# A change to a kernel

A Trainium2 kernel in Tile. Each change is traced through the code before it is run; then its result is given, and at the end why.

## The inputs

From the reference program:

~~~python
D_MODEL = 2048
BATCH = 1
SEQ = 512
DEPTH = 1
N_META = 16
CONV_K = 4
GDN_HEADS = 8
GDN_DK = 128
GDN_DV = 128
GDN_CHUNK = 64
GLA_HEADS = 4
GLA_DK = 128
GLA_DV = 256
GLA_CHUNK = 16
GLA_GATE_RANK = 16
GLA_GATE_NORMALIZER = 16.0
GDN_QK = GDN_HEADS * GDN_DK
GDN_V = GDN_HEADS * GDN_DV
GLA_QK = GLA_HEADS * GLA_DK
GLA_V = GLA_HEADS * GLA_DV
MIX_WIDTH = GDN_V + GLA_V
D_FF = -(-8 * D_MODEL // (3 * 256)) * 256
IN_SPLITS = (2 * GDN_QK + GDN_V, GDN_V, GDN_HEADS, GDN_HEADS, GLA_QK, GLA_QK, GLA_V, GLA_V, GLA_GATE_RANK)
D_IN = sum(IN_SPLITS)
IN_OFFSETS = tuple(int(i) for i in np.cumsum(IN_SPLITS)[:-1])
NORM_EPS = 1e-6
kernel_name = "hybrid_gdn_gla_meta_block"
_first_inputs = setup_inputs
_narrow_inputs = setup_inputs
~~~

The reference program's inputs, by name, type and shape:

~~~text
x: float32 [1, 512, 2048]
meta_tokens: float32 [16, 2048]
attn_norm_w: float32 [1, 2048]
w_in: float32 [1, 2048, 7200]
gdn_conv_w: float32 [1, 4, 3072]
gdn_a_log: float32 [1, 8]
gdn_dt_bias: float32 [1, 8]
gdn_norm_w: float32 [1, 128]
gla_gate_w2: float32 [1, 16, 512]
gla_gate_b: float32 [1, 512]
gla_norm_w: float32 [1, 256]
w_out: float32 [1, 2048, 2048]
ffn_norm_w: float32 [1, 2048]
w_gate: float32 [1, 2048, 5632]
w_up: float32 [1, 2048, 5632]
w_down: float32 [1, 5632, 2048]
final_norm_w: float32 [2048]
~~~

## The kernel

This version passes the check below. Parts that the changes do not touch are left out, as marked.

~~~python
import math
from contextlib import ExitStack
import concourse.bass as bass
import concourse.tile as tile
from concourse import mybir
from concourse.masks import make_identity
from concourse._compat import with_exitstack
F32 = mybir.dt.float32
F32R = mybir.dt.float32r
I32 = mybir.dt.int32
AF = mybir.ActivationFunctionType
ALU = mybir.AluOpType
AX = mybir.AxisListType.X
PSUM = bass.MemoryType.PSUM
DRAM = bass.MemoryType.DRAM
P = 128
D = 2048
KT = D // P
NM = 16
T = 512
NT = T // P
L = NM + T
HL = L // 2
DFF = 5632
EPS = 1e-6
GH, DK = 8, 128
LH = 4
O_Q, O_K, O_V, O_Z, O_A = 0, 1024, 2048, 3072, 4096
O_LQ, O_LK, O_LV, O_LR, O_LO = 4112, 4624, 5136, 6160, 7184
NCH = 5
AR = 21
TB = 11
RAW = 2
WB = 3
DMA_NS = (500, 3500)
SEM_NS = 200
WARM = 9
ORDER = "q0 k0 a0 v0 q1 k1 v1 q2 k2 v2 q3 k3 v3 Q0 V0 V1 Q1 V2 V3 z0 z1 z2 z3 R0 R1 R2 R3"
ZC = 1
EAGER = 1
LATE = 3
SPARE = 2
LIM = 6500
SP_CONV = 2
SP_GLA = 2
SQ = 1
SG = 1
INV = 2
PTB = 8
UB = 3
T4 = 2
N2S = 24
KBLK = (12, 12, 10, 6, 4)
CS = [NM] + [P] * 4
CO = [0] + [NM + P * i for i in range(4)]
class Clock:
    now = 0.0
    last = None
    dma = 0.0
    chain = 0.0
class Paced:
    def __init__(self, eng, clock, fixed, rate):
        self.eng, self.clock, self.fixed, self.rate = eng, clock, fixed, rate
        self.end = 0.0
    def __getattr__(self, name):
        f, ck = getattr(self.eng, name), self.clock
        def issue(*args, **kw):
            out = kw.get("out", args[0] if args else None)
            if name == "dma_start":
                ck.dma = max(ck.dma + DMA_NS[0], ck.chain + DMA_NS[1])
            elif self.rate is None:
                n = math.prod(out.shape[1:])
                cost = n / 2.4 * (1 if kw.get("rhs", out).dtype == F32R else 4) + 4
                ck.now += cost
                ck.chain = max(ck.chain, ck.now) + SEM_NS
# ... lines 76 to 87 left out
):
    nc = tc.nc
    clock = Clock()
    V, A, G, PE, SP = (Paced(*a) for a in (
        (nc.vector, clock, 80, 0.96), (nc.scalar, clock, 170, 1.4), (nc.gpsimd, clock, 200, 0.8),
        (nc.tensor, clock, 0, None), (nc.sync, clock, 0, 1.0)))
    mm = PE.matmul
    LN_EXP = "natural_log_exp_and_others"
    def pool(stack, name, **kw):
        return stack.enter_context(tc.tile_pool(name=name, bufs=kw.pop("bufs", 1), **kw))
    const = pool(ctx, "const")
    wp = pool(ctx, "wp")
    psD = pool(ctx, "psD", bufs=4, space=PSUM)
    psM = pool(ctx, "psM", bufs=4, space=PSUM)
    dram = pool(ctx, "dram", bufs=2, space=DRAM)
    sMx, sAr, sNB, sNA = ExitStack(), ExitStack(), ExitStack(), ExitStack()
    mx = pool(sMx, "mx")
# ... lines 105 to 107 left out
    def pd(name):
        return psD.tile([P, 512], F32, name=name, tag="d")
    def pm(name):
        return psM.tile([P, 512], F32, name=name, tag="m")
    live, promised = [0], [0]
    def ta(name, w=L):
        live[0] += 1
        return ar.tile([P, 536], F32, name=name, tag="a")[:, 0:w]
    def tb(name, dt=F32):
        return mx.tile([P, 2, P], dt, name=name, tag="b", bufs=TB)
    def two(ap):
        return ap.rearrange("p (h c) -> p h c", h=2)
    def flat(ap):
        return ap.rearrange("p a b -> p (a b)")
    tasks = []
    def tick():
        for t in list(tasks):
            if max(V.end, A.end) > clock.now + LIM:
                break
            if t[1] <= clock.now:
                step(t)
        clock.chain = clock.now
    def step(t):
        clock.chain = clock.now
        clock.dma = 0.0
        t[1] = math.inf
        try:
            t[1] = (next(t[0]) or 0) + max(clock.chain, clock.dma)
        except StopIteration:
            tasks.remove(t)
    def spawn(gen):
        tasks.append([gen, 0])
    def drain():
        while tasks:
            clock.now += 500
            tick()
    def need(ok):
        stop = clock.now + 1e6
        while not ok():
            assert clock.now < stop
            clock.now += 200
            tick()
    hooks = []
    flags = set()
    def until(f):
        while f not in flags:
            yield
    def free(n):
        live[0] -= n
    def room(n, spare):
        while live[0] + n > AR - spare:
            yield
    def room_now(n):
        promised[0] -= n
        need(lambda: live[0] + n <= AR)
    held = {}
    def acquire(tag, n=1):
        while held.get(tag, 0) >= n:
            yield
        held[tag] = held.get(tag, 0) + 1
    def release(tag):
        held[tag] -= 1
    granules = []
    state = {"dma": 0, "split": 0}
    def grow(i):
        while len(granules) <= i and jobs:
            next_job()
    def fetch(i, eng=A):
        grow(i)
        while state["dma"] <= min(i, len(granules) - 1):
            g = granules[state["dma"]]
            g["raw"] = wp.tile([P, g["kk"], g["cols"]], F32, name="raw", tag="raw", bufs=RAW)
            for ap, c in g["loads"]:
                eng.dma_start(out=g["raw"][:, :, c:c + ap.shape[-1]], in_=ap)
            state["dma"] += 1
    def split(i):
        grow(i)
        while state["split"] <= min(i, len(granules) - 1):
            fetch(state["split"])
            g = granules[state["split"]]
            state["split"] += 1
            raw = g.pop("raw")
            if "split" in g:
                g["w"] = g["split"](raw)
                continue
            last_split()
            h = wp.tile([P, g["kk"], g["cols"]], F32R, name="wh", tag="wh", bufs=WB)
            l = wp.tile([P, g["kk"], g["cols"]], F32R, name="wl", tag="wl", bufs=WB)
            A.copy(out=h, in_=raw)
            V.tensor_tensor(out=l, in0=raw, in1=h.bitcast(F32), op=ALU.subtract)
            g["w"] = (h, l)
    def run_granules(a, b):
        for i in range(a, b):
            g = granules[i]
            split(i + WB - 2)
            fetch(i + WB + RAW - 2)
            for n, u in enumerate(g["units"]):
                u(*g["w"])
                clock.chain = clock.now
                if n == (5 if hooks else 0):
                    split(i + WB - 1)
                if hooks:
                    hooks.pop(0)()
                else:
                    tick()
            split(i + WB - 1)
            g.pop("w", None)
            if g["after"]:
                g["after"]()
    A.preload_act_table_set(LN_EXP)
    ident = const.tile([P, P], F32, name="ident")
    make_identity(nc, ident)
    onesR = const.tile([P, P], F32R, name="onesR")
    ones = onesR.bitcast(F32)
    one_c = const.tile([P, 1], F32, name="one_c")
    V.memset(one_c, 1.0)
    V.tensor_copy(out=onesR, in_=one_c.to_broadcast([P, P]))
    eps_c = const.tile([P, 1], F32, name="eps_c")
    V.memset(eps_c, EPS)
    eps_q = const.tile([P, 1], F32, name="eps_q")
    V.memset(eps_q, EPS * DK)
    colA = const.tile([P, P], F32, name="colA")
    colB = const.tile([P, 8], F32, name="colB")
    rowsA, rowsB = mx.tile([P, P], F32, name="rowsA"), tb("rowsB")
    rowsB = flat(rowsB)[:, 0:P]
    mt = [mx.tile([P, 4, 2, P], F32, name="nt", tag="nt", bufs=2).rearrange("p a b c -> p (a b c)") for _ in range(2)]
    A.dma_start(out=rowsA[96:112], in_=attn_w.rearrange("o (r c) -> (o r) c", c=P))
    A.dma_start(out=rowsA[112:128], in_=ffn_w.rearrange("o (r c) -> (o r) c", c=P))
    A.dma_start(out=rowsA[0:96], in_=conv_w.rearrange("o i (t c) -> (o i t) c", c=P))
    for g in range(2):
        A.dma_start(out=mt[g][0:NM], in_=meta[:, 1024 * g:1024 * g + 1024])
# ... lines 239 to 241 left out
    tri = mx.tile([P, P], F32, name="tri")
    suR = mx.tile([P, P], F32R, name="suR")
    su = suR.bitcast(F32)
    hi64 = mx.tile([P, 1], F32, name="hi64")
    rowm = mx.tile([P, NCH], F32, name="rowm")
    bd32 = mx.tile([P, P], F32, name="bd32")
    lm = {s: mx.tile([P, 64], F32, name=f"lm{s}") for s in (1, 2, 4, 8, 16, 32, 64)}
    alog_b = mx.tile([P, GH], F32, name="alog_b")
    dtb_b = mx.tile([P, GH], F32, name="dtb_b")
    z64 = mx.tile([P, 2, P], F32, name="z64")
    z128 = mx.tile([P, 2, P], F32, name="z128")
    idd = dram.tile([33, 32], F32, name="idd", tag="idd", bufs=1)
    ntms = [mx.tile([32, 2, 32], F32, name=f"ntm{i}") for i in range(2)]
# ... lines 255 to 266 left out
        def blocks(dst, step, w):
            n, m = dst.shape[1:]
            G.affine_select(out=dst, in_=ones[:, 0:n * m].rearrange("p (n m) -> p n m", m=m),
                            pattern=[[-step, n], [0, m]], compare_op=ALU.is_ge, fill=0.0, base=0, channel_multiplier=1)
            G.affine_select(out=dst, in_=dst, pattern=[[step, n], [0, m]], compare_op=ALU.is_ge, fill=0.0,
                            base=w - 1, channel_multiplier=-1)
# ... lines 273 to 278 left out
        SP.dma_start(out=rowsB[0:1], in_=gdn_w)
        SP.dma_start(out=rowsB[1:3], in_=gla_w.rearrange("o (r c) -> (o r) c", c=P))
        SP.dma_start(out=rowsB[3:7], in_=gate_b.rearrange("o (r c) -> (o r) c", c=P))
        SP.dma_start(out=alog_b, in_=a_log[0].partition_broadcast(P))
        SP.dma_start(out=dtb_b, in_=dt_bias[0].partition_broadcast(P))
        SP.dma_start(out=idd[0:32, :], in_=ident[0:32, 0:32])
        SP.dma_start(out=idd[32:33, :], in_=ident[64:65, 0:32])
# ... lines 286 to 288 left out
        V.tensor_copy(out=colB, in_=cps[:, 0:8])
        flags.add("consts")
    def rstd_of(dst, ssq, n):
        A.activation(out=dst, in_=ssq, func=AF.Ln, bias=eps_c[0:ssq.shape[0]], scale=1.0 / n)
        A.activation(out=dst, in_=dst, func=AF.Exp, scale=-0.5)
    def row_bcast(*jobs):
        for _, cols, dg in jobs:
            n, t = cols.shape
            V.tensor_tensor(out=dg[0:n, 0:t * n].rearrange("p (t n) -> p t n", n=n),
                            in0=ident[0:n, None, 0:n].to_broadcast([n, t, n]),
                            in1=cols.unsqueeze(2).to_broadcast([n, t, n]), op=ALU.mult)
        yield
        for dst, cols, dg in jobs:
            n, t = cols.shape
            ps = pm("rb")
            mm(out=ps[:, 0:t * n], lhsT=ones[0:n, :], rhs=dg[0:n, 0:t * n], start=True, stop=True)
            V.tensor_copy(out=dst, in_=ps[:, 0:t * n])
    nA = [npA.tile([P, 8, L], F32R, name=f"nA{i}") for i in range(2)]
    nB = [npB.tile([P, 8, L], F32R, name=f"nB{i}") for i in range(2)]
    def nk(k):
        return [(nA if k < 8 else nB)[i][:, k % 8, :] for i in range(2)]
    R1 = const.tile([P, L], F32, name="R1")
    xv = x.rearrange("b (t p) d -> p (b t) d", p=P)
    ssq = const.tile([P, NT, 4], F32, name="ssq")
    ssm4 = const.tile([NM, 4], F32, name="ssm4")
    ssm = const.tile([NM, 1], F32, name="ssm")
    rs4 = const.tile([P, NT], F32, name="rs4")
    xq = [[ta(f"x{g}_{t}", 512) for t in range(NT)] for g in range(4)]
    def load_x(g):
        for t in range(NT):
            SP.dma_start(out=xq[g][t], in_=xv[:, t, 512 * g:512 * g + 512])
    def n_meta():
        mps = pm("mps")
        for k in range(KT):
            PE.transpose(out=mps[:, NM * k:NM * k + NM], in_=mt[k // 8][0:NM, P * (k % 8):P * (k % 8) + P],
                         identity=ident[0:NM, 0:NM])
        mtmp = flat(tb("mtmp")).rearrange("p (k c) -> p k c", c=NM)
        V.tensor_tensor(out=mtmp, in0=mps[:, 0:256].rearrange("p (k c) -> p k c", c=NM),
                        in1=aw.unsqueeze(2).to_broadcast([P, KT, NM]), op=ALU.mult)
        for i, n in enumerate((nA, nB)):
            A.copy(out=n[0][:, :, 0:NM], in_=mtmp[:, 8 * i:8 * i + 8, :])
            V.tensor_tensor(out=n[1][:, :, 0:NM], in0=mtmp[:, 8 * i:8 * i + 8, :],
                            in1=n[0][:, :, 0:NM].bitcast(F32), op=ALU.subtract)
    n_done = [0]
    def n_tile(k):
        ps = pm("xT")
        for t in range(NT):
            PE.transpose(out=ps[:, P * t:P * t + P], in_=xq[k // 4][t][:, P * (k % 4):P * (k % 4) + P],
                         identity=ident)
        h, l = nk(k)
        A.activation(out=h[:, NM:L], in_=ps, func=AF.Copy, scale=aw[:, k:k + 1])
        V.scalar_tensor_tensor(out=l[:, NM:L], in0=ps, scalar=aw[:, k:k + 1], in1=h[:, NM:L].bitcast(F32),
                               op0=ALU.mult, op1=ALU.subtract)
        n_done[0] = k + 1
    def junk():
        return mx.tile([P, L], F32, name="sg1", tag="sg1", bufs=SG)[:, 0:512]
    def x_sq(g, t):
        A.activation(out=junk(), in_=xq[g][t], func=AF.Square, accum_out=ssq[:, t, g:g + 1])
    def m_sq(g):
        A.activation(out=junk()[0:NM], in_=mt[g // 2][0:NM, 512 * (g % 2):512 * (g % 2) + 512], func=AF.Square,
                     accum_out=ssm4[:, g:g + 1])
    def t_norm():
        V.tensor_reduce(out=rs4, in_=ssq, axis=AX, op=ALU.add)
        V.tensor_reduce(out=ssm, in_=ssm4, axis=AX, op=ALU.add)
        rstd_of(rs4, rs4, D)
        rstd_of(ssm, ssm, D)
        yield
        yield from row_bcast((R1[:, 0:NM], ssm, mx.tile([P, L], F32, name="dg", tag="sg1", bufs=SG)),
                             (R1[:, NM:L], rs4, mx.tile([P, L], F32, name="dg", tag="sq", bufs=SQ)))
        flags.add("R1")
    w_in_v = w_in[0].rearrange("(k p) c -> p k c", p=P)
    def job(loads, evac, full=True, cols=256, mw=P, kk=4, after=None, mid=None, begin=None, hv=None):
        nct = max(1, cols // P)
        hv = hv or ([(0, HL), (HL, L)] if full else [(NM, L)])
        bank = {}
        def unit(ct, k, i):
            def f(wh, wl):
                if k == 0:
                    if ct == 0 and begin:
                        begin()
                    bank[ct] = [pd("dn") for _ in hv]
                w_h, w_l = (w[:, i, mw * ct:mw * ct + mw] for w in (wh, wl))
                need(lambda: k < n_done[0])
                n_h, n_l = nk(k)
                for lhs, mov, pi in ((w_h, n_h, 0), (w_h, n_l, 1), (w_l, n_h, 2)):
                    for hi, (a, b) in enumerate(hv):
                        mm(out=bank[ct][hi][0:mw, 0:b - a], lhsT=lhs, rhs=mov[:, a:b],
                           start=(k == 0 and pi == 0), stop=(k == KT - 1 and pi == 2))
                if k == KT - 1:
                    need(lambda: "R1" in flags)
                    for hi, (a, b) in enumerate(hv):
                        evac(ct, bank[ct][hi][0:mw, 0:b - a], a, b)
            return f
# ... lines 382 to 386 left out
    def r1_evac(dst):
        def ev(ct, ps, a, b):
            V.tensor_tensor(out=dst[ct][:, a:b], in0=ps, in1=R1[0:ps.shape[0], a:b], op=ALU.mult)
        return ev
    tokc = mx.tile([P, NCH, 32], F32, name="tokc")
    gT = mx.tile([P, NCH, GH], F32, name="gT")
    gTH = mx.tile([P, NCH, GH], F32R, name="gTH")
    gTL = mx.tile([P, NCH, GH], F32R, name="gTL")
    bT = mx.tile([P, NCH, GH], F32, name="bT")
    t1 = mx.tile([P, NCH, GH], F32, name="t1")
    t2 = mx.tile([P, NCH, GH], F32, name="t2")
    nea = mx.tile([P, GH], F32, name="nea")
    exg = mx.tile([P, 3, NCH, GH], F32, name="exg")
    neg_egc = mx.tile([P, NCH, GH], F32, name="neg_egc")
    abT = mx.tile([64, L], F32, name="abT")
    def ab_job():
        hv = [(0, HL), (HL, L)]
        bank = []
        def split_ab(raw):
            w = wp.tile([P, 8, 64], F32R, name="wab", tag="wh", bufs=WB)
            A.copy(out=w[:, :, 0:32], in_=raw)
            V.tensor_tensor(out=w[:, :, 32:64], in0=raw, in1=w[:, :, 0:32].bitcast(F32), op=ALU.subtract)
            return (w,)
        def unit(k):
            def f(w):
                if k == 0:
                    bank.extend(pd("dn") for _ in hv)
                n_h, n_l = nk(k)
                for rows, mov, first in ((32, n_l, False), (64, n_h, False)) if k else ((64, n_h, True), (32, n_l, False)):
                    for ps, (a, b) in zip(bank, hv):
                        mm(out=ps[0:rows, 0:HL], lhsT=w[:, k % 8, 0:rows], rhs=mov[:, a:b], start=first,
                           stop=(k == KT - 1 and rows == 64))
                if k == KT - 1:
                    for ps, (a, b) in zip(bank, hv):
                        V.tensor_tensor(out=abT[:, a:b], in0=ps[0:64, 0:HL], in1=R1[0:64, a:b], op=ALU.mult)
                    spawn(t_ab())
            return f
# ... lines 424 to 430 left out
        ps = pm("abt")
# ... lines 432 to 435 left out
        V.tensor_copy(out=tokc[0:NM, 0, :], in_=halves[0:NM, 0, 0:32])
        V.tensor_copy(out=tokc[:, 1:NCH, :], in_=halves[:, 1:NCH, 0:32])
        V.tensor_tensor(out=tokc[0:NM, 0, :], in0=tokc[0:NM, 0, :], in1=halves[0:NM, 0, 32:64], op=ALU.add)
        V.tensor_tensor(out=tokc[:, 1:NCH, :], in0=tokc[:, 1:NCH, :], in1=halves[:, 1:NCH, 32:64], op=ALU.add)
        bc = lambda ap: ap[:, None, :].to_broadcast([P, NCH, GH])
        V.tensor_tensor(out=t1, in0=tokc[:, :, 16:24], in1=bc(dtb_b), op=ALU.add)
        yield
        A.activation(out=t2, in_=t1, func=AF.Abs)
        A.activation(out=t2, in_=t2, func=AF.Exp, scale=-1.0)
        A.activation(out=t2, in_=t2, func=AF.Ln, bias=one_c)
        A.activation(out=nea, in_=alog_b, func=AF.Exp)
        A.activation(out=bT, in_=tokc[:, :, 24:32], func=AF.Exp, scale=-1.0)
        yield
        V.scalar_tensor_tensor(out=t1, in0=t1, scalar=0.0, in1=t2, op0=ALU.max, op1=ALU.add)
        V.scalar_tensor_tensor(out=t1, in0=t1, scalar=-1.0, in1=bc(nea), op0=ALU.mult, op1=ALU.mult)
        V.tensor_tensor(out=gT, in0=t1, in1=rowm.unsqueeze(2).to_broadcast([P, NCH, GH]), op=ALU.mult)
        V.tensor_scalar(out=bT, in0=bT, scalar1=1.0, scalar2=None, op0=ALU.add)
        V.reciprocal(out=bT, in_=bT)
        V.tensor_copy(out=gTH, in_=gT)
        V.tensor_tensor(out=gTL, in0=gT, in1=gTH.bitcast(F32), op=ALU.subtract)
        yield
        ps = pm("gc")
        for i, m in enumerate((tri, su, ones)):
            mm(out=ps[:, 40 * i:40 * i + 40], lhsT=m, rhs=flat(gT), start=True, stop=True)
        A.activation(out=exg.rearrange("p i c h -> p (i c h)"), in_=ps[:, 0:120], func=AF.Exp)
        V.tensor_scalar(out=neg_egc, in0=exg[:, 0], scalar1=-1.0, scalar2=None, op0=ALU.mult)
        flags.add("ab")
    OM = [None] * 16
    mixd = dram.tile([KT, P, T], F32, name="mixd", tag="mixd", bufs=1)
    def sigmoid(dst, src):
        A.activation(out=dst, in_=src, func=AF.Exp, scale=-1.0)
        A.activation(out=dst, in_=dst, func=AF.Ln, bias=one_c)
        A.activation(out=dst, in_=dst, func=AF.Exp, scale=-1.0)
    def t_silu(t, w):
        yield from acquire("sg1", SG)
        sg = mx.tile([P, L], F32, name="sg1", tag="sg1", bufs=SG)[:, 0:w]
        sigmoid(sg, t)
        yield
        V.tensor_tensor(out=t, in0=t, in1=sg, op=ALU.mult)
        release("sg1")
    def squares(t, w):
        sH = mx.tile([P, L], F32R, name="sqH", tag="sqH", bufs=SQ)[:, 0:w]
        sL = mx.tile([P, L], F32R, name="sqL", tag="sqL", bufs=SQ)[:, 0:w]
        sq = mx.tile([P, L], F32, name="sq", tag="sq", bufs=SQ)[:, 0:w]
        A.activation(out=sq, in_=t, func=AF.Square)
        A.copy(out=sH, in_=sq)
        V.tensor_tensor(out=sL, in0=sq, in1=sH.bitcast(F32), op=ALU.subtract)
        return sq, (sH, sL)
    pres = {}
    def gdn_job(j, gi):
        def begin():
            room_now(2)
            pres[j, gi] = [ta("pre", L + 3) for _ in range(2)]
            for p_ in pres[j, gi]:
                G.memset(p_[:, 0:3], 0.0)
        def ev(ct, ps, a, b):
            V.tensor_tensor(out=pres[j, gi][ct][:, 3 + a:3 + b], in0=ps, in1=R1[:, a:b], op=ALU.mult)
        hv = ((NM - 4, 270), (270, L)) if gi == 0 else None
        job([((O_Q, O_K, O_V)[gi] + 256 * j, 256, 0)], ev, begin=begin, hv=hv,
            after=lambda: flags.add(("pre", j, gi)))
# ... lines 496 to 504 left out
        A.activation(out=acc, in_=pre[:, o:L], func=AF.Copy, scale=colA[:, t:t + 1])
# ... lines 506 to 531 left out
    def blk(ap, odd):
        return ap.rearrange("p h (a b c) -> p h a b c", a=2, b=2)[:, :, :, odd, :]
    def t_pair(j):
# ... lines 535 to 544 left out
        dn = dram.tile([34, 32, 32], F32, name="dn", tag="dn")
        dy = dram.tile([34, 33, 32], F32, name="dy", tag="dy")
        yield from acquire("nt", 2)
        nt = mx.tile([P, 4, 2, P], F32, name="nt", tag="nt", bufs=2)
        ntm = ntms[j % 2]
        PTs = []
        def decays(c):
            n = CS[c]
            g2 = []
            for gx in (gTH, gTL):
                t = tb("g2", F32R)
                G.tensor_tensor(out=t[0:n, :, 0:n], in0=tri[0:n, None, 0:n].to_broadcast([n, 2, n]),
                                in1=gx[0:n, c, hs:hs + 2].bitcast(F32).unsqueeze(2).to_broadcast([n, 2, n]),
                                op=ALU.mult)
                g2.append(t)
            return g2
        g2 = decays(0)
        yield
        for c in range(NCH):
# ... lines 564 to 595 left out
            if c > 0:
                pt = mx.tile([P, 2, P], F32, name="pt", tag="pt", bufs=PTB)
# ... lines 598 to 610 left out
        bl = mx.tile([102, 32, 32], F32, name="bl", tag="bl")
        y = mx.tile([102, 11, 32], F32, name="y", tag="y")
        tmp = mx.tile([102, 128], F32, name="tmp", tag="tmp")
# ... lines 614 to 634 left out
        yc = mx.tile([P, 8, 32], F32, name="yc", tag="yc")
        xc = mx.tile([P, 8, 32], F32, name="xc", tag="xc")
        ym = mx.tile([32, 2, 32], F32, name="ym", tag="ym")
        for b in range(4):
            SP.dma_start(out=yc[32 * b:32 * b + 32], in_=dy[8 * b:8 * b + 8, 0:32].rearrange("x s c -> s x c"))
        SP.dma_start(out=ym, in_=dy[32:34, 0:32].rearrange("x s c -> s x c"))
        yield
        V.transpose(out=flat(xc), in_=flat(yc))
        bdv = bd32.rearrange("p (a b) -> p a b", b=32)
        S = mx.tile([P, 2, P], F32, name="S", tag="S")
        ready = {}
        def prepare(c):
            n, o = CS[c], CO[c]
            if c > 0:
                i = c - 1
                yx = mx.tile([P, 2, 320], F32, name="yx", tag="yx", bufs=2)
# ... lines 651 to 730 left out
        def t_prepare():
            for h in range(2):
                yield from until(("conv", j, 2, h))
            for c in range(NCH):
                if c > 1:
                    yield from until(("scanned", j, c - 2))
                yield from prepare(c)
                yield
                if c == NCH - 1:
                    free(2)
                flags.add(("prepared", j, c))
# ... lines 742 to 757 left out
        ps = None
# ... lines 759 to 775 left out
    def gate_job(base, j, **kw):
        def begin():
            room_now(2)
            zss[base, j] = [ta("zt", T) for _ in range(2)]
        def ev(ct, ps, a, b):
            V.tensor_tensor(out=zss[base, j][ct], in0=ps, in1=R1[:, a:b], op=ALU.mult)
        kw.setdefault("after", lambda: flags.add(("z", base, j)))
        job([((O_Z if base == 0 else O_LR) + 256 * j, 256, 0)], ev, full=False, begin=begin, **kw)
# ... lines 784 to 797 left out
    def gla_qk_job(j):
        def beginq():
            room_now(4)
            lqk[j] = [ta("lq", T) for _ in range(2)], [ta("lk") for _ in range(2)]
        def evq(ct, ps, a, b):
            V.scalar_tensor_tensor(out=lqk[j][0][ct], in0=ps, scalar=float(DK) ** -0.5, in1=R1[:, a:b],
                                   op0=ALU.mult, op1=ALU.mult)
        def evk(ct, ps, a, b):
            V.tensor_tensor(out=lqk[j][1][ct][:, a:b], in0=ps, in1=R1[:, a:b], op=ALU.mult)
        job([(O_LQ + 256 * j, 256, 0)], evq, full=False, begin=beginq)
        job([(O_LK + 256 * j, 256, 0)], evk, after=lambda: flags.add(("lk", j)))
    def gla_v_job(h):
        def begin():
            room_now(2)
            lvs[h] = [ta("lv") for _ in range(2)]
        def ev(ct, ps, a, b):
            V.tensor_tensor(out=lvs[h][ct][:, a:b], in0=ps, in1=R1[:, a:b], op=ALU.mult)
        job([(O_LV + 256 * h, 256, 0)], ev, begin=begin, after=lambda: flags.add(("lv", h)))
    def t_gla(h):
# ... lines 817 to 836 left out
        A.activation(out=e, in_=e, func=AF.Exp, scale=-1.0)
        A.activation(out=e, in_=e, func=AF.Ln, bias=one_c)
        yield
        V.tensor_tensor(out=F, in0=F, in1=e, op=ALU.subtract)
# ... lines 841 to 844 left out
        ps = pm("sc")
# ... lines 846 to 848 left out
        V.tensor_tensor(out=scv, in0=ps.rearrange("p (c x) -> p c x", x=P),
                        in1=ident[:, None, :].to_broadcast([P, 4, P]), op=ALU.mult)
        yield from acquire("nt", 2)
        kst = mx.tile([P, 4, 2, P], F32, name="nt", tag="nt", bufs=2).rearrange("p a b c -> p (a b c)")
# ... lines 853 to 888 left out
        tot = mx.tile([P, 4], F32, name="tot", tag="tot", bufs=2)
        A.activation(out=tot, in_=F[:, NM + P - 1:L:P], func=AF.Exp, scale=1.0 / 16.0)
        A.activation(out=Gx, in_=Gx, func=AF.Exp, scale=1.0 / 16.0)
        A.activation(out=F[:, NM:L], in_=F[:, NM:L], func=AF.Exp, scale=1.0 / 16.0)
        V.tensor_tensor(out=k, in0=k, in1=Gx, op=ALU.mult)
        V.tensor_tensor(out=q, in0=q, in1=F[:, NM:L], op=ALU.mult)
# ... lines 895 to 903 left out
        def by_token(c):
            n, o = CS[c], CO[c]
            pt = pm("lT")
            for i, t in enumerate((k, v[0], v[1])):
                PE.transpose(out=pt[0:n, P * i:P * i + P], in_=t[:, o:o + n], identity=ident)
            kt, vf = flat(tb("lkt")), flat(tb("lvt"))
            A.copy(out=kt[0:n, 0:P], in_=pt[0:n, 0:P])
            A.copy(out=vf[0:n], in_=pt[0:n, P:3 * P])
            tok[c] = kt, vf
        S = flat(tb("lS"))
# ... lines 914 to 941 left out
    sMA, sH, sMB = ExitStack(), ExitStack(), ExitStack()
    mH, mL = [None] * KT, [None] * KT
    def mix_tile(k, pl, stage):
        h, l = (pl.tile([P, T], F32R, name=f"m{q}{k}") for q in "HL")
        SP.dma_start(out=stage, in_=mixd[k])
        def f():
            A.copy(out=h, in_=stage)
            V.tensor_tensor(out=l, in0=stage, in1=h.bitcast(F32), op=ALU.subtract)
            mH[k], mL[k] = h, l
        return f
    def mix_tiles(ks, pl, stage, done):
        pend = []
        ks = list(ks)
        while ks or pend:
            while ks and len(pend) < 3:
                k = ks.pop(0)
                pend.append((mix_tile(k, pl, stage()), clock.now + DMA_NS[1]))
                clock.dma = 0.0
            f, t = pend.pop(0)
            while clock.now < t:
                yield
            f()
            done()
            yield
    def low_done():
        sNA.close()
        mixA = hbox["mixA"] = pool(sMA, "mixA", side="right")
        def stage():
            return ta("mst", T)
        def t_mixA():
            yield from room(3, 0)
            yield from mix_tiles(range(8), mixA, stage, lambda: free(1))
        spawn(t_mixA())
    jobs = ORDER.split()
    tiles = dict(q=2, k=2, v=2, a=0, Q=4, V=2, z=2, R=2)
    def next_job():
# ... lines 978 to 999 left out
        if not jobs:
            state["in"] = len(granules)
            granules.extend(rest)
    w_out_v = w_out[0].rearrange("(k p) c -> p k c", p=P)
    hbox = {}
    def tok_major(banks, wv, kbase, ktot, cb, pairs, done, new, used=lambda k: None):
        for g in range(ktot // 2):
            def unit(t, i, g=g):
                def f(wh, wl):
                    k = 2 * g + i
                    if k == 0:
                        banks[t] = new()
                    ts = slice(P * t, P * t + P)
                    need(lambda: pairs(k))
                    hi, lo = pairs(k)
                    for pi, (lhs, mov) in enumerate(((hi, wh), (lo, wh), (hi, wl))):
                        mm(out=banks[t], lhsT=lhs[:, ts], rhs=mov[:, i, :],
                           start=(k == 0 and pi == 0), stop=(k == ktot - 1 and pi == 2))
                    if t == NT - 1:
                        used(k)
                    if k == ktot - 1:
                        done(t, cb, banks[t])
                return f
            granules.append(dict(
                loads=[(wv[:, kbase + 2 * g:kbase + 2 * g + 2, 512 * cb:512 * cb + 512], 0)], kk=2, cols=512,
                units=[unit(t, i) for t in range(NT) for i in range(2)], after=None))
    places = []
    def place():
        pl, tag = places.pop(0)
        return pl.tile([P, T], F32R, name="pl", tag=tag), (pl, tag)
    def t_places(n):
        while len(places) < n:
            yield
    def wo_used(k):
        places.extend([(mix_pool(k), f"m{q}{k}") for q in "HL"])
    ssh = const.tile([P, NT, 4], F32, name="ssh")
    s1c = const.tile([P, NT], F32, name="s1c")
    r2c = const.tile([P, NT], F32, name="r2c")
    R2 = R1[:, 0:T]
    hd = dram.tile([P, NT, D], F32, name="hd", tag="hd", bufs=1)
    def junk2():
        return hbox["st"].tile([P, T], F32, name="jk", tag="jk", bufs=3)
    def wo_done(t, cb, ps):
        need(lambda: ("h", cb) in flags)
        hv = hbox["h"][cb][:, t, :]
        V.tensor_tensor(out=hv, in0=hv, in1=ps, op=ALU.add)
        A.activation(out=junk2(), in_=hv, func=AF.Square, accum_out=ssh[:, t, cb:cb + 1])
    def t_h(cb):
        h = hbox["h"][cb] = hbox["up"].tile([P, NT, T], F32, name="h", tag="h", bufs=2)
        for i in range(0, NT, 2):
            A.dma_start(out=h[:, i:i + 2, :], in_=xv[:, i:i + 2, T * cb:T * cb + T])
            yield
        flags.add(("h", cb))
    B = [None] * (KT // 2)
    def t_scale():
        s = s1c
        rstd_of(s, ssh[:, :, 0], T)
        dg = hbox["dg"] = hbox["up"].tile([P, NT, P], F32, name="dgs", tag="dgs")
        V.tensor_tensor(out=dg, in0=ident[:, None, :].to_broadcast([P, NT, P]),
                        in1=s.unsqueeze(2).to_broadcast([P, NT, P]), op=ALU.mult)
        yield
    def t_n2(cb):
        h = hbox["h"][cb]
        yield from acquire("n2")
        yield
        if cb == 0:
            yield from t_scale()
        for j in (2 * cb, 2 * cb + 1):
            bt = hbox["up"].tile([P, 4, 256], F32, name="bt", tag="t4", bufs=T4)
            for i in range(2):
                k = 2 * j + i
                ps = pm("hT")
                c = 128 * (k % 4)
                for t in range(NT):
                    mm(out=ps[:, P * t:P * t + P], lhsT=h[:, t, c:c + P], rhs=hbox["dg"][:, t, :], start=True, stop=True)
                A.activation(out=bt[:, 2 * i:2 * i + 2, :], in_=ps, func=AF.Copy, scale=fw[:, k:k + 1])
            b12, b11, b22, b21 = (bt[:, i, :] for i in range(4))
            yield
            rt = hbox["up"].tile([P, 4, 256], F32, name="rt", tag="t4", bufs=T4)
            q, r1, r2, r3 = (rt[:, i, :] for i in range(4))
            V.tensor_tensor(out=r1, in0=b11, in1=b12, op=ALU.subtract)
            V.tensor_tensor(out=r2, in0=b22, in1=r1, op=ALU.subtract)
            V.tensor_tensor(out=q, in0=b21, in1=r2, op=ALU.subtract)
            V.scalar_tensor_tensor(out=r3, in0=b22, scalar=-1.0, in1=b12, op0=ALU.mult, op1=ALU.subtract)
            yield from t_places(7)
            pl = [place() for _ in range(7)]
            todo = list(zip(pl, (b11, b21, b22, q, r1, r2, r3)))
            for part in (todo[:3], todo[3:]):
                for (p_, _), src in part:
                    A.copy(out=p_[:, 0:256], in_=src)
                for (p_, _), src in part:
                    V.tensor_tensor(out=p_[:, 256:512], in0=src, in1=p_[:, 0:256].bitcast(F32), op=ALU.subtract)
                yield
            B[j] = pl
        SP.dma_start(out=hd[:, :, T * cb:T * cb + T], in_=h)
        release("n2")
        if cb < 2:
            yield from t_h(cb + 2)
        if cb == 3:
            V.tensor_reduce(out=r2c, in_=ssh, axis=AX, op=ALU.add)
            rstd_of(r2c, r2c, D)
# ... lines 1101 to 1105 left out
    for cb in range(4):
        tok_major({}, w_out_v, 0, KT, cb, lambda k: mH[k] and (mH[k], mL[k]), wo_done, lambda: pd("wo"),
                  wo_used if cb == 3 else lambda k: None)
    n_wo = len(granules)
    w_gate_v = w_gate[0].rearrange("(k p) c -> p k c", p=P)
    w_up_v = w_up[0].rearrange("(k p) c -> p k c", p=P)
    w_dn_v = w_down[0].rearrange("(k p) c -> p k c", p=P)
    KD = DFF // P
    NU = DFF // 128
    actd = dram.tile([KD, P, T], F32, name="actd", tag="actd", bufs=1)
    late = []
    def between():
        if late:
            late.pop(0)()
    def last_split():
        f = hbox.pop("split", None)
        if f:
            f()
    def split_up(raw):
        r = raw.rearrange("p (j q) (m c) -> p j (q m) c", q=2, m=2)
        a21, a11, a22, a12 = (r[:, :, i, :] for i in range(4))
        up = hbox["up"]
        ah = up.tile([P, 2, 3, P], F32R, name="ah", tag="ah", bufs=UB)
        al = up.tile([P, 2, 3, P], F32R, name="al", tag="al", bufs=UB)
        sh = wp.tile([P, 2, 4, P], F32R, name="sh", tag="wh", bufs=WB)
        sl = wp.tile([P, 2, 4, P], F32R, name="sl", tag="wl", bufs=WB)
        s = up.tile([P, 2, 4, P], F32, name="us", tag="us", bufs=2)
        A.copy(out=ah, in_=r[:, :, 1:4, :])
        V.tensor_tensor(out=s[:, :, 0:2, :], in0=r[:, :, 1:3, :], in1=r[:, :, 0:1, :].to_broadcast([P, 2, 2, P]),
                        op=ALU.subtract)
        between()
        V.tensor_tensor(out=al, in0=r[:, :, 1:4, :], in1=ah.bitcast(F32), op=ALU.subtract)
        V.tensor_tensor(out=s[:, :, 2, :], in0=s[:, :, 1, :], in1=a11, op=ALU.add)
        between()
        last_split()
        V.tensor_tensor(out=s[:, :, 3, :], in0=a12, in1=s[:, :, 2, :], op=ALU.subtract)
        between()
        A.copy(out=sh, in_=s)
        hbox["split"] = lambda: V.tensor_tensor(out=sl, in0=s, in1=sh.bitcast(F32), op=ALU.subtract)
        return [[(ah[:, j, i, :], al[:, j, i, :]) for i in range(3)]
                + [(sh[:, j, i, :], sl[:, j, i, :]) for i in range(4)] for j in range(2)],
    PRODUCTS = (((5, 5), (2, 1)), ((3, 6), (4, 4)), ((1, 3), (6, 2)), ((0, 0),))
    sgs = {}
    def up_block(n):
        banks = []
        wv, c0 = (w_gate_v, w_up_v)[n % 2], 256 * (n // 2)
        def evac():
            def two_(ps):
                return ps.rearrange("p (a b) -> p a b", a=2)
            if n % 2 == 0:
                need(lambda: "R2" in flags)
                sgs[0] = hbox["up"].tile([P, 2, 4, 256], F32, name="cu", tag="h", bufs=2)
            cu = sgs[0][:, n % 2]
            p1 = hbox["up"].tile([P, 1, 256], F32, name="p1", tag="p1")
            ba, bb, bc, bd = banks
            A.copy(out=p1[:, 0, :], in_=bd[:, 0:256])
            yield
            V.tensor_tensor(out=cu[:, 0:4:3, :], in0=p1.to_broadcast([P, 2, 256]), in1=two_(ba), op=ALU.add)
            yield
            V.tensor_tensor(out=cu[:, 1:3, :], in0=cu[:, 0:1, :].to_broadcast([P, 2, 256]), in1=two_(bb), op=ALU.add)
            yield
            V.tensor_tensor(out=cu[:, 0, :], in0=cu[:, 1, :], in1=bb[:, 256:512], op=ALU.add)
            V.tensor_tensor(out=cu[:, 1:3, :], in0=cu[:, 1:3, :], in1=two_(bc), op=ALU.add)
            yield
            cu = cu.rearrange("p (m h) c -> p m (h c)", m=2)
            if n % 2 == 0:
                V.tensor_tensor(out=cu, in0=cu, in1=R2.unsqueeze(1).to_broadcast([P, 2, T]), op=ALU.mult)
                A.activation(out=cu, in_=cu, func=AF.Silu)
                if n == NU - 2:
                    A.preload_act_table_set(LN_EXP)
            else:
                V.tensor_tensor(out=cu, in0=cu, in1=sgs[0][:, 0].rearrange("p (m h) c -> p m (h c)", m=2), op=ALU.mult)
                SP.dma_start(out=actd[n - 1:n + 1].rearrange("k p t -> p k t"), in_=cu)
            yield
        def at_end():
            steps = evac()
            late.extend([lambda: next(steps)] * 5)
        for g in range(4):
            def unit(i, b, g=g):
                def f(w):
                    j = 2 * g + i
                    if j == 0:
                        if n == 1 and b == 0:
                            need(lambda: "R2" in flags)
                        banks.append((pd if n % 2 == 0 else pm)("ub"))
                    need(lambda: B[j])
                    for half, (wi, bi) in enumerate(PRODUCTS[b]):
                        (wh, wl), x_ = w[i][wi], B[j][bi][0]
                        out = banks[b][:, 256 * half:256 * half + 256]
                        for pi, (lhs, mov) in enumerate(((wh, x_[:, 0:256]), (wh, x_[:, 256:512]), (wl, x_[:, 0:256]))):
                            mm(out=out, lhsT=lhs, rhs=mov, start=(j == 0 and half == 0 and pi == 0),
                               stop=(j == KT // 2 - 1 and half == len(PRODUCTS[b]) - 1 and pi == 2))
                    if n == NU - 1 and b == 3:
                        places.extend(p_ for _, p_ in B[j])
                return f
            granules.append(dict(
                loads=[(wv[:, 4 * g:4 * g + 4, c0:c0 + 256], 0)], kk=4, cols=256, split=split_up,
                units=[unit(i, b) for i in range(2) for b in range(4)],
                after=at_end if g == 3 else None))
    for n in range(NU):
        up_block(n)
    n_up = len(granules)
    ssf = const.tile([P, NT, 4], F32, name="ssf")
    rf = const.tile([P, NT], F32, name="rf")
    ov = out.rearrange("b (t p) d -> p (b t) d", p=P)
    acts = {}
    lw = {}
    def dn_done(t, cb, ps):
        need(lambda: "h" in flags)
        hv = hbox["hf"][:, t, 512 * cb:512 * cb + 512]
        V.scalar_tensor_tensor(out=hv, in0=ps, scalar=r2c[:, t:t + 1], in1=hv, op0=ALU.mult, op1=ALU.add)
    def dn_last(t, cb, ps):
        h, fwb = hbox["hf"], hbox["fwb"]
        dn_done(t, cb, ps)
        hv = h[:, t, 512 * cb:512 * cb + 512]
        A.activation(out=junk2(), in_=hv, func=AF.Square, accum_out=ssf[:, t, cb:cb + 1])
        r = rf[:, t:t + 1]
        if cb == 3:
            V.tensor_reduce(out=r, in_=ssf[:, t, :], axis=AX, op=ALU.add)
            rstd_of(r, r, D)
        V.tensor_tensor(out=hv, in0=hv, in1=fwb[:, 512 * cb:512 * cb + 512], op=ALU.mult)
        if cb == 3:
            for c, eng in ((0, V), (1, A), (2, V), (3, A)):
                hv = h[:, t, 512 * c:512 * c + 512]
                if eng is V:
                    V.tensor_scalar(out=hv, in0=hv, scalar1=r, scalar2=None, op0=ALU.mult)
                else:
                    A.activation(out=hv, in_=hv, func=AF.Copy, scale=r)
                SP.dma_start(out=ov[:, t, 512 * c:512 * c + 512], in_=hv)
    def t_stream(what):
        pend = []
        what = list(what)
        while what or pend:
            while what and len(pend) < 3:
                src, dst, key = what.pop(0)
                raw = junk2()
                A.dma_start(out=raw, in_=src)
                pend.append((raw, dst, key, clock.now + DMA_NS[1]))
                clock.dma = 0.0
            raw, dst, key, t = pend.pop(0)
            while clock.now < t:
                yield
            yield from t_places(2)
            (h, ph), (l, pl) = place(), place()
            A.copy(out=h, in_=raw)
            V.tensor_tensor(out=l, in0=raw, in1=h.bitcast(F32), op=ALU.subtract)
            dst[key] = h, l, ph, pl
            yield
    kb = [sum(KBLK[:i]) for i in range(len(KBLK) + 1)]
    LK = kb[-2]
    for k0, k1 in zip(kb[:-2], kb[1:-1]):
        def used(k, k0=k0):
            places.extend(acts[k0 + k][2:])
        for cb in range(4):
            tok_major({}, w_dn_v, k0, k1 - k0, cb, lambda k, k0=k0: (k0 + k in acts) and acts[k0 + k][0:2], dn_done,
                      lambda: pd("dwn"), used if cb == 3 else lambda k: None)
    def run_last():
        for t in range(NT):
            ts = slice(P * t, P * t + P)
            for cb in range(4):
                ps = pm("dwn")
                for k in range(LK, KD):
                    wh, wl = lw[k, cb][0:2]
                    hi, lo = acts[k][0:2]
                    for pi, (lhs, mov) in enumerate(((hi, wh), (lo, wh), (hi, wl))):
                        mm(out=ps, lhsT=lhs[:, ts], rhs=mov, start=(k == LK and pi == 0),
                           stop=(k == KD - 1 and pi == 2))
                dn_last(t, cb, ps)
    rest = granules[:]
    granules.clear()
    with tc.manual_schedule():
        load_x(0)
        fetch(0, SP)
        load_x(1)
        fetch(1, SP)
        load_x(2)
        load_x(3)
        warm = pm("warm")
        ones_w = mx.tile([P, L], F32R, name="ones_w", tag="sqH", bufs=SQ)[:, 0:512]
        V.tensor_copy(out=ones_w, in_=one_c.to_broadcast([P, 512]))
        for _ in range(WARM):
            mm(out=warm, lhsT=onesR, rhs=ones_w, start=True, stop=True)
        clock.now = clock.chain = 0.0
        cps = pm("cps")
        PE.transpose(out=cps[:, 0:P], in_=rowsA, identity=ident)
        V.tensor_copy(out=colA, in_=cps[:, 0:P])
        for k in range(2):
            n_tile(k)
        split(0)
        n_meta()
        for k in range(2, 4):
            n_tile(k)
        squares_left = [lambda g=g, t=t: x_sq(g, t) for g in range(4) for t in range(NT)]
        squares_left[8:8] = [lambda g=g: m_sq(g) for g in range(4)]
        for k in range(4, KT):
            hooks.append(lambda k=k: n_tile(k))
            hooks.append(lambda n=2 if k < 12 else 1: [squares_left.pop(0)() for _ in range(n) if squares_left])
        def start():
            while squares_left:
                squares_left.pop(0)()
            free(16)
            for t in [t_norm(), t_consts()] + [t_pair(j) for j in range(4)]:
                spawn(t)
            tick()
# ... lines 1310 to 1312 left out
        i = 0
        while jobs or i < state["in"]:
            run_granules(i, i + 1)
            i += 1
        n_in = state["in"]
        run_granules(n_in, n_in + 1)
        drain()
        sNB.close()
        sAr.close()
        sMx.close()
        n2p = pool(sH, "n2p")
        hbox["st"] = pool(sH, "st")
        mixB = pool(sH, "mixB")
        sU = ExitStack()
        hbox["up"] = pool(sU, "up")
        hbox["h"] = {}
        places.extend((n2p, f"n{i}") for i in range(N2S))
        def t_mixB():
            yield from mix_tiles(range(8, KT), mixB, junk2, lambda: None)
            yield from t_h(0)
            yield 5000
            yield from t_h(1)
        mix_pool = lambda k: hbox["mixA"] if k < 8 else mixB
        spawn(t_mixB())
        for cb in range(4):
            run_granules(n_in + max(1, 8 * cb), n_in + 8 * cb + 8)
            spawn(t_n2(cb))
        run_granules(n_in + n_wo, n_in + n_up - 4)
        spawn(t_stream([(actd[k], acts, k) for k in range(LK)]
                       + [(actd[k], acts, k) for k in range(LK, KD)]
# ... lines 1343 to 1346 left out
        sU.close()
        dp = pool(sH, "dp")
        h = hbox["hf"] = dp.tile([P, NT, D], F32, name="hf")
        fwb = hbox["fwb"] = dp.tile([P, D], F32, name="fwb")
        def t_hf():
            for cb in range(4):
                A.dma_start(out=h[:, :, 512 * cb:512 * cb + 512], in_=hd[:, :, 512 * cb:512 * cb + 512])
                yield
            flags.add("h")
            A.dma_start(out=fwb, in_=final_w.partition_broadcast(P))
        spawn(t_hf())
        run_granules(n_in + n_up, len(granules))
        drain()
        run_last()
        sH.close()
        sMA.close()
_INS = ['x', 'meta_tokens', 'attn_norm_w', 'w_in', 'gdn_conv_w', 'gdn_a_log', 'gdn_dt_bias', 'gdn_norm_w',
        'gla_gate_w2', 'gla_gate_b', 'gla_norm_w', 'w_out', 'ffn_norm_w', 'w_gate', 'w_up', 'w_down',
        'final_norm_w']
_OUTS = [((1, T, D), 'float32')]
def kernel(**inputs):
# ... lines 1368 to 1374 left out
    for name in _INS:
        a = _np.ascontiguousarray(inputs[name])
        arrays[f"in_{name}_dram"] = a
        args.append(nc.dram_tensor(f"in_{name}_dram", a.shape, _mybir.dt.from_np(a.dtype), kind="ExternalInput").ap())
    for i, (shape, dtype) in enumerate(_OUTS):
        dt = _mybir.dt.from_np(_np.dtype(dtype))
        args.append(nc.dram_tensor(f"out_{i}_dram", shape, dt, kind="ExternalOutput").ap())
# ... lines 1382 to 1387 left out
~~~

## The check

Each version is built for the chip and then run in the instruction-level simulator with its race detector on. The run must end, and the outputs must be finite and agree with the reference within bounds. A version can fail by a data race, a semaphore race, a deadlock, NaN or inf, wrong values, a read of memory that it has not written, or a refusal by the build. The simulator fills memory that was never written with NaN and refuses most reads of bytes that still belong to an earlier tile. Tile gives a tile its slot at its first write; tiles of one tag take their slots in the order in which the code first writes them, while other ready work may be reordered; a deadlock over slots is found when the kernel is built.

## Change 1, to the kernel above

~~~diff
--- before.py
+++ after.py
@@ -48,8 +48,7 @@
 INV = 2
 PTB = 8
 UB = 3
-T4 = 2
-N2S = 24
+N2S = 20
 KBLK = (12, 12, 10, 6, 4)
 CS = [NM] + [P] * 4
 CO = [0] + [NM + P * i for i in range(4)]
@@ -176,7 +175,8 @@
         grow(i)
         while state["dma"] <= min(i, len(granules) - 1):
             g = granules[state["dma"]]
-            g["raw"] = wp.tile([P, g["kk"], g["cols"]], F32, name="raw", tag="raw", bufs=RAW)
+            pl, tag, n = g.get("place", (None, "raw", RAW))
+            g["raw"] = (pl or wp).tile([P, g["kk"], g["cols"]], F32, name="raw", tag=tag, bufs=n)
             for ap, c in g["loads"]:
                 eng.dma_start(out=g["raw"][:, :, c:c + ap.shape[-1]], in_=ap)
             state["dma"] += 1
@@ -201,6 +201,8 @@
             g = granules[i]
             split(i + WB - 2)
             fetch(i + WB + RAW - 2)
+            if len(granules) > state["dma"] and granules[state["dma"]].get("ahead") and state["dma"] == i + WB + RAW - 1:
+                fetch(state["dma"])
             for n, u in enumerate(g["units"]):
                 u(*g["w"])
                 clock.chain = clock.now
@@ -1041,14 +1043,15 @@
         return hbox["st"].tile([P, T], F32, name="jk", tag="jk", bufs=3)
     def wo_done(t, cb, ps):
         need(lambda: ("h", cb) in flags)
-        hv = hbox["h"][cb][:, t, :]
+        hv = hbox["h"][cb][t]
         V.tensor_tensor(out=hv, in0=hv, in1=ps, op=ALU.add)
         A.activation(out=junk2(), in_=hv, func=AF.Square, accum_out=ssh[:, t, cb:cb + 1])
     def t_h(cb):
-        h = hbox["h"][cb] = hbox["up"].tile([P, NT, T], F32, name="h", tag="h", bufs=2)
-        for i in range(0, NT, 2):
-            A.dma_start(out=h[:, i:i + 2, :], in_=xv[:, i:i + 2, T * cb:T * cb + T])
-            yield
+        h = hbox["h"][cb] = [hbox["hq"].tile([P, T], F32, name="h", tag=f"h{cb % 2}{t}") for t in range(NT)]
+        for t in range(NT):
+            A.dma_start(out=h[t], in_=xv[:, t, T * cb:T * cb + T])
+            if t % 2:
+                yield
         flags.add(("h", cb))
     B = [None] * (KT // 2)
     def t_scale():
@@ -1065,17 +1068,17 @@
         if cb == 0:
             yield from t_scale()
         for j in (2 * cb, 2 * cb + 1):
-            bt = hbox["up"].tile([P, 4, 256], F32, name="bt", tag="t4", bufs=T4)
+            bt = hbox["up"].tile([P, 4, 256], F32, name="bt", tag="t4", bufs=2)
             for i in range(2):
                 k = 2 * j + i
                 ps = pm("hT")
                 c = 128 * (k % 4)
                 for t in range(NT):
-                    mm(out=ps[:, P * t:P * t + P], lhsT=h[:, t, c:c + P], rhs=hbox["dg"][:, t, :], start=True, stop=True)
+                    mm(out=ps[:, P * t:P * t + P], lhsT=h[t][:, c:c + P], rhs=hbox["dg"][:, t, :], start=True, stop=True)
                 A.activation(out=bt[:, 2 * i:2 * i + 2, :], in_=ps, func=AF.Copy, scale=fw[:, k:k + 1])
             b12, b11, b22, b21 = (bt[:, i, :] for i in range(4))
             yield
-            rt = hbox["up"].tile([P, 4, 256], F32, name="rt", tag="t4", bufs=T4)
+            rt = hbox["up"].tile([P, 4, 256], F32, name="rt", tag="t4", bufs=2)
             q, r1, r2, r3 = (rt[:, i, :] for i in range(4))
             V.tensor_tensor(out=r1, in0=b11, in1=b12, op=ALU.subtract)
             V.tensor_tensor(out=r2, in0=b22, in1=r1, op=ALU.subtract)
@@ -1091,7 +1094,10 @@
                     V.tensor_tensor(out=p_[:, 256:512], in0=src, in1=p_[:, 0:256].bitcast(F32), op=ALU.subtract)
                 yield
             B[j] = pl
-        SP.dma_start(out=hd[:, :, T * cb:T * cb + T], in_=h)
+        for t in range(NT):
+            SP.dma_start(out=hd[:, t, T * cb:T * cb + T], in_=h[t])
+        if cb >= 2:
+            places.extend((hbox["hq"], f"h{cb % 2}{t}") for t in range(NT))
         release("n2")
         if cb < 2:
             yield from t_h(cb + 2)
@@ -1134,14 +1140,16 @@
         V.tensor_tensor(out=s[:, :, 0:2, :], in0=r[:, :, 1:3, :], in1=r[:, :, 0:1, :].to_broadcast([P, 2, 2, P]),
                         op=ALU.subtract)
         between()
-        V.tensor_tensor(out=al, in0=r[:, :, 1:4, :], in1=ah.bitcast(F32), op=ALU.subtract)
+        last_split()
+        between()
         V.tensor_tensor(out=s[:, :, 2, :], in0=s[:, :, 1, :], in1=a11, op=ALU.add)
         between()
-        last_split()
         V.tensor_tensor(out=s[:, :, 3, :], in0=a12, in1=s[:, :, 2, :], op=ALU.subtract)
-        between()
         A.copy(out=sh, in_=s)
-        hbox["split"] = lambda: V.tensor_tensor(out=sl, in0=s, in1=sh.bitcast(F32), op=ALU.subtract)
+        def low():
+            V.tensor_tensor(out=al, in0=r[:, :, 1:4, :], in1=ah.bitcast(F32), op=ALU.subtract)
+            V.tensor_tensor(out=sl, in0=s, in1=sh.bitcast(F32), op=ALU.subtract)
+        hbox["split"] = low
         return [[(ah[:, j, i, :], al[:, j, i, :]) for i in range(3)]
                 + [(sh[:, j, i, :], sl[:, j, i, :]) for i in range(4)] for j in range(2)],
     PRODUCTS = (((5, 5), (2, 1)), ((3, 6), (4, 4)), ((1, 3), (6, 2)), ((0, 0),))
@@ -1154,8 +1162,8 @@
                 return ps.rearrange("p (a b) -> p a b", a=2)
             if n % 2 == 0:
                 need(lambda: "R2" in flags)
-                sgs[0] = hbox["up"].tile([P, 2, 4, 256], F32, name="cu", tag="h", bufs=2)
-            cu = sgs[0][:, n % 2]
+                sgs[0] = hbox["up"].tile([P, 4, 256], F32, name="sg", tag="t4", bufs=2)
+            cu = sgs[0] if n % 2 == 0 else hbox["up"].tile([P, 4, 256], F32, name="up", tag="t4", bufs=2)
             p1 = hbox["up"].tile([P, 1, 256], F32, name="p1", tag="p1")
             ba, bb, bc, bd = banks
             A.copy(out=p1[:, 0, :], in_=bd[:, 0:256])
@@ -1174,7 +1182,7 @@
                 if n == NU - 2:
                     A.preload_act_table_set(LN_EXP)
             else:
-                V.tensor_tensor(out=cu, in0=cu, in1=sgs[0][:, 0].rearrange("p (m h) c -> p m (h c)", m=2), op=ALU.mult)
+                V.tensor_tensor(out=cu, in0=cu, in1=sgs[0].rearrange("p (m h) c -> p m (h c)", m=2), op=ALU.mult)
                 SP.dma_start(out=actd[n - 1:n + 1].rearrange("k p t -> p k t"), in_=cu)
             yield
         def at_end():
@@ -1199,11 +1207,12 @@
                         places.extend(p_ for _, p_ in B[j])
                 return f
             granules.append(dict(
-                loads=[(wv[:, 4 * g:4 * g + 4, c0:c0 + 256], 0)], kk=4, cols=256, split=split_up,
+                loads=[(wv[:, 4 * g:4 * g + 4, c0:c0 + 256], 0)], kk=4, cols=256, split=split_up, ahead=True,
                 units=[unit(i, b) for i in range(2) for b in range(4)],
                 after=at_end if g == 3 else None))
     for n in range(NU):
         up_block(n)
+    up_granules = granules[n_wo:]
     n_up = len(granules)
     ssf = const.tile([P, NT, 4], F32, name="ssf")
     rf = const.tile([P, NT], F32, name="rf")
@@ -1323,9 +1332,12 @@
         n2p = pool(sH, "n2p")
         hbox["st"] = pool(sH, "st")
         mixB = pool(sH, "mixB")
+        hbox["hq"] = pool(sH, "hq")
         sU = ExitStack()
         hbox["up"] = pool(sU, "up")
         hbox["h"] = {}
+        for g in up_granules[2::3]:
+            g["place"] = (hbox["up"], "raw", 1)
         places.extend((n2p, f"n{i}") for i in range(N2S))
         def t_mixB():
             yield from mix_tiles(range(8, KT), mixB, junk2, lambda: None)
~~~

### Trace

1. Diff hunks in order.
 - Constants: `T4` goes, `N2S` 24 to 20.
 - `fetch`: the raw tile may come from another pool, tag and count through `g["place"]`; the default is still `wp`, "raw", `RAW` = 2.
 - `run_granules`: one additional `fetch` if the next granule has `ahead`.
 - `wo_done`, `t_h`, `t_n2`: h becomes four [P,T] tiles, tags `h{cb%2}{t}` in pool `hq`. The store becomes four DMAs, and for cb>=2 those tags join `places`.
 - `split_up`: the `al` subtract moves into the deferred `low`; `last_split` moves up.
 - `evac`: gate and up tiles take tag "t4", 2 bufs.
 - Up granules get `ahead=True`; `up_granules[2::3]` get place (`up`, "raw", 1).
 - Pool `hq` is opened on `sH`.

2. Space. Removed per partition: 4 n tiles x 2048 = 8192 B, and the "h" tag 2 x 8192 = 16384 B. Added: `hq` 8 x 2048 = 16384 B, raw 4 x 256 x 4 = 4096 B. The net is 4096 B less. Closed.

3. Do the places still suffice? B[0] to B[7] take 7 each, 56 in all. Supply: 20, then 32 from `wo_used` in cb 3, making 52; `t_n2(2)` adds 4 `h0t`, making 56. B[2] needs 21, so it waits for wo cb 3, k=0. B[3] needs 28, reached at k=3. Then `t_n2(1)` goes on to `t_h(3)`, while `wo_done` for cb 3 asks for ("h", 3) only at k=15. B[4] and B[5] need 42, reached at k=10. B[7] takes place 56, available once `t_n2(2)` ends. No cycle here.

4. The h slots. `h[0]` and `h[2]` share tags `h0t`; `t_h(2)` is emitted after the stores of `h[0]`. The F32R `place()` tiles on `h0t` come after the stores of `h[2]` in code order. They have equal bytes. `hq` lies on `sH` below `sU`, so `sU.close()` leaves it alive for the later `t_stream` places. Fine.

5. t4 ring. `sgs[0]` is taken at even n, the up tile at odd n, two slots alternating. The next `sg` reuses the slot of the previous `sg`, last read by the odd multiply emitted before it. The first `sg` comes after `need(R2)`, hence after all bt/rt use. The actd store reads `cu`, which a later up tile waits for. Closed.

6. Deferred `low` in steady state. At granule i, splits are emitted through i+1, and the low of i+1 is pending. The additional call emits the DMA for raw i+4, whose slot is that of i+1 in the ring of three. Does the slot wait on the scalar queue close a cycle? The release needs V's `low(i+1)`, emitted in `split(i+2)`. Before it V has only `s[:, :, 0:2]` and one `between()`. The evac's first step holds only `A.copy` of p1; its fourth step, in the following split, is vector work on older data. `low(i+1)` reads `ah` and writes `sl` from `sh`, both copied by A before this DMA. So V can proceed, and the DMA is eventually freed.

7. Does a `need` in unit 0 add an A-to-V dependence behind that DMA? R2 for n==1, b==0 is such a place. The printed `rstd_of(r2c, r2c, D)` is emitted in the step that sets B[7], before it. What then remains, as far as printed in `row_bcast`, is a vector multiply, a matmul and a vector copy. The R2 tail (lines 1101 to 1105) is left out. No cycle shows.

8. Now the boundary between w_out and up granules. Steady state relied on three raw slots. Which slots do the first up granules use? Count relative to `n_in`: w_out granules are 0 to 31 (4 x 8), up granules begin at 32. `up_granules[2::3]` gives relative 34, 37, 40; granules 32 and 33 have no place, so they use `wp` "raw" with 2 bufs.

9. Run i=28. Iteration 27 ended with `split(29)`, so the split state is 30. At the top of 28, `split(29)` does nothing and `fetch(31)` makes `state["dma"]` 32. The condition holds: `granules[32].get("ahead")` is true and 32 == 28 + 3 + 2 - 1. So `fetch(32)` issues immediately. Live in `wp` "raw": raw 30, raw 31 (both fetched, neither split), and now raw 32. Two slots hold three tiles.

10. Who frees a slot for raw 32? The oldest is raw 30. Its readers are `A.copy(out=h, in_=raw)` and `V.tensor_tensor(out=l, in0=raw, ...)` in `split(30)`, which is emitted after unit 0 of granule 28. `fetch` defaults to `eng=A`, so the DMA of raw 32 sits on the scalar queue before that `A.copy`. DMA engines do not wait on semaphores; the Trainium skill's DMA page puts the wait on the issuing sequencer. Thus A stands at the DMA, waiting for the release of raw 30, which requires a copy behind it on A. The cycle is closed within one queue.

11. Could something split 30 earlier? Only `split` calls advance it: `split(i + WB - 2)` is 29, `split(i + WB - 1)` is 30 after n==0. `fetch` does not split. The earlier w_out granules have no `ahead`, so the additional fetch did not fire before. Could reordering help? The kernel is under `tc.manual_schedule()`, and these instructions are on one engine in code order; the printed code gives no means for the copy to pass.

12. The same happens at i=29: granule 33 would also go to `wp` while 31 and 32 are unsplit there. Only from 34 on does the third slot carry its share. The start index 2 does not match the point where the third outstanding load begins.

13. Remaining: at the end of up, granules of w_down have no `ahead`, so no additional fetch occurs. They return to `wp` after up granule 87 of the up list. 87 % 3 = 0 and 86 % 3 = 2, so 86 is in `up`, while 85 and 87 are in `wp`. For the first w_down fetch at its i, i+3 reuses a slot whose reader may be the deferred low; that is a vector wait only.

14. Weighing: places, h tags, t4 and space hold. The certain fault is the load of the first up granule, requested while both `wp` raw slots hold tiles whose release lies behind it on the scalar queue. The build's slot scheduling should find no way forward, so a deadlock is forecast. The residual doubt is how far the builder may reorder that DMA.

Verdict before the run: it deadlocks (chance of passing: 12 in 100).

### Result

The version deadlocked.

~~~text
DeadlockException: Deadlock detected!
Tile raw_10447 (needed by I-10448, InstDMACopy from kernel.py::80) is waiting for a slot of tag 'raw' (without tag= or offset=, a tile's tag is its name) of pool 'wp' (bufs=2); all of that tag's slots are held by raw_10407, raw_10445.
If the tiles on a line above must be live at the same time, raise bufs= for their tag or give some of them another tag.
  line 1394, in kernel: with _tile.TileContext(nc) as tc:
~~~

## Trying a fix

Steps 8 to 10 found it: raw_10447 is the load of granule 32 (I-10448), and raw_10407 and raw_10445 are granules 30 and 31 in `wp`. The repair must put granule 32, and every third one after it, in `up`; the slice start decides that.

~~~diff
--- before.py
+++ after.py
@@ -1337,5 +1337,5 @@
         hbox["up"] = pool(sU, "up")
         hbox["h"] = {}
-        for g in up_granules[2::3]:
+        for g in up_granules[0::3]:
             g["place"] = (hbox["up"], "raw", 1)
         places.extend((n2p, f"n{i}") for i in range(N2S))
~~~

Granules 32, 35, 38 go to `up`. Granule 33 then follows 30 and 34 follows 31 in `wp`, both split already. From 35 on each load waits only for the deferred `low`, and no byte is added. The risk is a `need` in unit 0 of granules 33 to 36: if B or R2 is late, `t_n2` may put scalar work behind the load and vector work before `low`. B should be ready by then, so passing is likely. Chance of passing: 82 in 100.

The patched version deadlocked.

~~~text
DeadlockException: Deadlock detected!
Tile raw_10872 (needed by I-10873, InstDMACopy from kernel.py::80) is waiting for a slot of tag 'raw' (without tag= or offset=, a tile's tag is its name) of pool 'wp' (bufs=2); all of that tag's slots are held by raw_10683, raw_10743.
If the tiles on a line above must be live at the same time, raise bufs= for their tag or give some of them another tag.
  line 1394, in kernel: with _tile.TileContext(nc) as tc:
~~~

### A second try, on top of the first

The first fault is gone; the risk forecast in the first try now shows. An up granule makes about 56 names, 60 with four banks, so raw_10683, raw_10743 and raw_10872 are likely granules 36, 37 and 39. Granule 39 is loaded ahead at i=35 and waits on the scalar queue for `low` of 36, emitted only in `split(37)`, after unit 0. Unit 0 first runs `need(lambda: B[j])` for B[6], and its ticks emit the rest of `t_n2`: scalar copies behind that load, and vector subtracts that read them before `low`. That closes the cycle. The load ahead must start after every B and R2 exist. Block 0 uses all B and block 1 asks for R2, so blocks from 3 on, first loaded ahead at i=40, are clear.

~~~diff
--- before.py
+++ after.py
@@ -1208,5 +1208,5 @@
                 return f
             granules.append(dict(
-                loads=[(wv[:, 4 * g:4 * g + 4, c0:c0 + 256], 0)], kk=4, cols=256, split=split_up, ahead=True,
+                loads=[(wv[:, 4 * g:4 * g + 4, c0:c0 + 256], 0)], kk=4, cols=256, split=split_up, ahead=n > 2,
                 units=[unit(i, b) for i in range(2) for b in range(4)],
                 after=at_end if g == 3 else None))
~~~

For blocks 0 to 2, from granule 35 on, the load of i+3 takes the slot of granule i, whose `low` was emitted one iteration earlier, and granules 32 to 34 wait for no `low`, so a `need` may tick freely. At i=40 granule 44 takes the `up` slot of 41, and no `need` of B or R2 is open. Space and slot order stay the same. What remains is a fault hidden further on, at the change to w_down or in left-out lines 1343 to 1346; passing is likely. Chance of passing: 85 in 100.

The patched version passed the check.

The run confirms that slot start 0 and `ahead=n > 2` together pass the check; the patched version was not run on a chip. The patch cures the fault and gives up the additional early load for granules 32 to 43 only. Granule 44 is the first loaded ahead. That B[6] was missing at i=35 was inferred from name counts. Starting at block 1 would still load granule 39 ahead at i=35; neither that nor starting at block 2 was tried. The first try says that the repair must put granule 32 in `up`, but that is needed only while granule 32 is loaded ahead. With `ahead=n > 2` the printed code shows no need for it: with the slice start left at 2, granules 32 and 33 are loaded at i=29 and i=30, after 30 and 31 were split. That combination was not run.

## Why change 1 failed

The first fault rests on the rule, from the code and the message, that a tile needs a free slot at its first write, and there the release was ordered behind that write on one queue. Before the change the load of granule i+3 took the slot of i+1, whose copy and subtract had both been emitted in iteration i-1.

The second fault has a wider form of the same rule. Where `tc.manual_schedule()` fixes the order on both queues, a load may wait for a release emitted later on another queue only if nothing emitted between them makes that queue wait for work behind the load. In the steady state that holds, because of the scalar engine's work `low` reads only what was copied before the load, and before `low` the vector engine has only `s[:, :, 0:2]` and one `between()`, neither of which makes it wait for work behind the load. A `need` in unit 0 breaks it when its ticks emit scalar work behind the load and vector work that reads it before `low`. The old order was safe there too, since no load waited for a deferred `low`.

On a chip. The build stops while the instructions are being ordered, so no program exists and nothing reaches a chip.

The trace in hindsight. The forecast was right. Steps 8 to 10 decided it.

Step 13 is false: "up granule 87 of the up list" is not the last. `NU` = 44 blocks of 4 give 176, so the last index is 175. With the slice as traced, 175 % 3 = 1 and 174 % 3 = 0 are in `wp`, and 173 % 3 = 2 is in `up`.

Step 6 looked at the steady state and holds there: the patched version passed with the load ahead from block 3 on. Step 7 asked the right question, what a `need` in unit 0 puts behind the load, but asked it only of R2 and not of `need(lambda: B[j])`; it also rested partly on the left-out R2 tail. Step 12's second trip was not run.

The pass of the patched version settles for the simulator that 20 places, the split h tiles, the t4 ring and the deferred `low` work.

To carry over. When a prefetch is deepened and only some loads get an extra slot elsewhere, count the live tiles per tag at the first trip of the deeper fetch, and check that each slot's release is emitted before the load that waits for it on the same queue. Where the release comes later on another queue, check also that nothing emitted in between makes that queue wait for work behind the load.
